# A change to a kernel

A Trainium2 kernel in raw Bass. Each change is traced through the code before it is run; then its result is given, and at the end why.

## The inputs

From the reference program:

~~~python
D_MODEL = 1024
BATCH = 1
SEQ = 1024
DEPTH = 1
N_MEM = 256
ATTN_HEADS = 8
ATTN_KV_HEADS = 2
ATTN_HEAD_DIM = 64
ATTN_WIDTH = ATTN_HEADS * ATTN_HEAD_DIM
ATTN_KV_WIDTH = ATTN_KV_HEADS * ATTN_HEAD_DIM
WINDOW = 128
BLOCK = 128
RET_HEADS = 4
RET_HEAD_DIM = 128
RET_WIDTH = RET_HEADS * RET_HEAD_DIM
RET_CHUNK = 128
MIX_WIDTH = ATTN_WIDTH + RET_WIDTH
IN_COLS = ATTN_WIDTH + 2 * ATTN_KV_WIDTH + 4 * RET_WIDTH
XA_HEADS = 4
XA_HEAD_DIM = D_MODEL // XA_HEADS
D_FF = -(-(8 * D_MODEL) // (3 * 256)) * 256
ROPE_THETA = 10000.0
EPS = 1e-6
kernel_name = "hybrid_swa_retention_memxattn_block"
_drawn_inputs = setup_inputs
def setup_inputs(seed: int = 0) -> dict:
    key = jax.random.key(seed)
    ks = jax.random.split(key, 24)
    f32 = jnp.float32
    def w(k, shape, fan_in):
        return jax.random.normal(k, shape, f32) * (fan_in ** -0.5)
    def gain(k, n):
        return 1.0 + 0.05 * jax.random.normal(k, (DEPTH, n), f32)
    base = 1.0 - jnp.exp2(-5.0 - jnp.arange(RET_HEADS, dtype=f32))
    base_logit = jnp.log(base / (1.0 - base))
    return {
        "x": jax.random.normal(ks[0], (BATCH, SEQ, D_MODEL), f32),
        "mem": jax.random.normal(ks[1], (BATCH, N_MEM, D_MODEL), f32),
        "norm_mix_pre": gain(ks[2], D_MODEL),
        "norm_mix_post": gain(ks[3], D_MODEL),
        "w_in": w(ks[4], (DEPTH, D_MODEL, IN_COLS), D_MODEL),
        "attn_sink": 0.5 * jax.random.normal(ks[5], (DEPTH, ATTN_HEADS), f32),
        "attn_out_norm": gain(ks[6], ATTN_WIDTH),
        "ret_decay_fwd": base_logit[None] + 0.1 * jax.random.normal(ks[7], (DEPTH, RET_HEADS), f32),
        "ret_decay_bwd": base_logit[None] + 0.1 * jax.random.normal(ks[8], (DEPTH, RET_HEADS), f32),
        "ret_gn": gain(ks[9], RET_WIDTH),
        "w_out": w(ks[10], (DEPTH, MIX_WIDTH, D_MODEL), MIX_WIDTH),
        "norm_xa_pre": gain(ks[11], D_MODEL),
        "norm_xa_post": gain(ks[12], D_MODEL),
        "norm_mem": gain(ks[13], D_MODEL),
        "xa_wq": w(ks[14], (DEPTH, D_MODEL, D_MODEL), D_MODEL),
        "xa_wkv": w(ks[15], (DEPTH, D_MODEL, 2 * D_MODEL), D_MODEL),
        "xa_wo": w(ks[16], (DEPTH, D_MODEL, D_MODEL), D_MODEL),
        "norm_ffn_pre": gain(ks[17], D_MODEL),
        "norm_ffn_post": gain(ks[18], D_MODEL),
        "ffn_w_gu": w(ks[19], (DEPTH, D_MODEL, 2 * D_FF), D_MODEL),
        "ffn_w_down": w(ks[20], (DEPTH, D_FF, D_MODEL), D_FF),
    }
def setup_inputs(seed=0):
    import zlib
    import numpy as np
    out = dict(_drawn_inputs(seed))
    spreads = {}
    factors = {'attn_sink': 8.0, 'ret_gn': 2.868}
    for name, (base, spread) in spreads.items():
        noise = np.random.default_rng([zlib.crc32(name.encode()), seed]).standard_normal(out[name].shape)
        drawn = base * np.exp(spread * noise) if base else spread * noise
        out[name] = __import__('jax').numpy.asarray(drawn.astype(out[name].dtype))
    for name, factor in factors.items():
        out[name] = (out[name] * factor).astype(out[name].dtype)
    return out
~~~

## The kernel

This version passes the check below. Parts that the changes do not touch are left out, as marked.

~~~python
from contextlib import ExitStack
import concourse.bass as bass
from concourse import mybir
import numpy as np
F32 = mybir.dt.float32
F32R = mybir.dt.float32r
ALU = mybir.AluOpType
ACT = mybir.ActivationFunctionType
AX = mybir.AxisListType
P = 128
D = 1024
S = 1024
NT = S // P
NK = D // P
N_MEM = 256
NM = N_MEM // P
AH, AKV, AD = 8, 2, 64
G = AH // AKV
RH, RD = 4, 128
# ... lines 20 to 22 left out
MASKED = -1e30
# ... lines 24 to 27 left out
ZP = 8
# ... lines 29 to 32 left out
RING = 4
FG = 256
NG = DFF // FG
U_Z = 0
U_O = U_Z + ZP * NK
U_KV = U_O + 2 * NK
U_Q = U_KV + 4 * NK
U_XO = U_Q + 2 * NK
U_F = U_XO + 2 * NK
U_END = U_F + NG * (NK + 4)
TURNED = dict(x=0, qk=16, c=42, mem=58, h2=62, k=78, h3=82)
ACT_EV = dict(x=0, z=16, qk=80, c=93, o=109, mem=125, h2=129, kv=145, k=153, q=157, xo=173, h3=189, end=205)
# ... lines 45 to 49 left out
I_H2, I_H3, I_END = 18, 34, 50
SEQ = [("post", 0)] + [step for t in range(1, NT) for step in (("post", t), ("pre", t - 1))] + [("pre", NT - 1)]
# ... lines 52 to 57 left out
def H2_HI(t):
    return ACT_EV["h2"] + 6 * (t // 2) + 2 + 2 * (t % 2)
def width(n):
    return (min(n + 2, NT) - max(n - 1, 0)) * P
def host_constants():
# ... lines 63 to 70 left out
    band = np.where(np.abs(off) <= P, 0.0, MASKED).astype(np.float32)
    decay = np.concatenate([np.maximum(diff, 0), np.maximum(-diff, 0),
                            np.broadcast_to(np.concatenate([i + 1, P - i]), (P, 2 * P))], 1).astype(np.float32)
    jv = np.repeat(np.stack([P - 1 - i, i], 1), RH, axis=1).astype(np.float32)
    return {
        "rope_tables": np.ascontiguousarray(np.concatenate([rope(AD), rope(RD)], 1)),
        "band": np.ascontiguousarray(band),
# ... lines 78 to 81 left out
def build(nc, x, mem, norm_mix_pre, norm_mix_post, w_in, attn_sink, attn_out_norm, ret_decay_fwd,
# ... lines 83 to 85 left out
    with ExitStack() as ctx:
        def sb(name, shape, dt=F32):
            return ctx.enter_context(nc.sbuf_tensor(name, shape, dt))
        def sem(name):
            return ctx.enter_context(nc.semaphore(name))
        def overlay(*layouts):
            made = {}
            for n, layout in enumerate(layouts):
                with ExitStack() as inner:
                    use = ctx if n == len(layouts) - 1 else inner
                    for name, shape, dt in layout:
                        made[name] = use.enter_context(nc.sbuf_tensor(name, shape, dt))
            return made
        ident = sb("ident", [P, P])
        band = sb("band", [P, 3 * P])
        raw = sb("raw", [P, RING, 512])
        w_hi = sb("w_hi", [P, RING, 512], F32R)
        w_lo = sb("w_lo", [P, RING, 512], F32R)
        gain_a = sb("gain_a", [P, D])
        gain_b = sb("gain_b", [P, D])
        dtab = sb("dtab", [P, RH, P])
        zero = sb("zero", [P, 1])
        eps = sb("eps", [P, 1])
        one = sb("one", [P, 1])
        sink = sb("sink", [P, AH])
        nsink = sb("nsink", [P, AH])
        dec = sb("dec", [P, 2 * RH])
        dec_t = sb("dec_t", [P, 3, 2 * RH])
        lg = sb("lg", [P, 2 * RH])
        cdec = sb("cdec", [P, 2 * RH])
        vpow = sb("vpow", [P, 2 * RH])
        vtab = sb("vtab", [P, 2 * RH])
        ss = sb("ss", [P, 64])
        rms = sb("rms", [P, 64])
        rstd = sb("rstd", [P, 64])
        wmx = sb("wmx", [P, NT, AH])
        wnm = sb("wnm", [P, NT, AH])
        wds = wmx
        wes = sb("wes", [P, NT, AH])
        wrs = sb("wrs", [P, NT, AH])
        wden = wrs
        wrd = sb("wrd", [P, NT, AH])
        st6 = sb("st6", [P, RH * NT, 6])
        mv = sb("mv", [P, RH * NT, 2])
        rsd = sb("rsd", [P, RH * NT])
        rrs = sb("rrs", [P, RH * NT])
        H = overlay(
            [("t_hi", [P, NK, S], F32R), ("t_lo", [P, NK, S], F32R)],
            [("states", [P, NT, 2, RD], F32), ("qdec", [P, 2, NT, P], F32), ("smt", [P, NT, P], F32)],
            [("qT", [P, G, S], F32), ("kT", [P, S], F32), ("rqT", [P, RH, S], F32), ("rkT", [P, RH, S], F32),
             ("sm", [P, 2, G, 3 * P], F32)],
        )
        t_hi, t_lo, qT, kT, rqT, rkT, sm = (H[n] for n in ("t_hi", "t_lo", "qT", "kT", "rqT", "rkT", "sm"))
# ... lines 139 to 141 left out
        Z = overlay(
            [("z", [P, NT, IN_COLS], F32), ("ropet", [P, 2 * NT * (AD // 2 + RD // 2)], F32),
             ("rope_a", [P, D], F32), ("rope_b", [P, D], F32)],
# ... lines 145 to 148 left out
            [("x1_1", [P, NT, D], F32), ("y_1", [P, NT, D], F32), ("vM_1", [P, NM, D], F32), ("kM_1", [P, NK, N_MEM], F32),
             ("m_hi", [P, NK, N_MEM], F32R), ("m_lo", [P, NK, N_MEM], F32R), ("mem_t", [P, NM, D], F32)],
            [("x1_2", [P, NT, D], F32), ("y_2", [P, NT, D], F32), ("vM_2", [P, NM, D], F32), ("kM_2", [P, NK, N_MEM], F32),
             ("pTx", [P, NM, XH, 512], F32), ("px", [P, 2, XH, N_MEM], F32)],
            [("x1_3", [P, NT, D], F32), ("qX", [P, NK, S], F32)],
            [("x1_5", [P, NT, D], F32), ("y_5", [P, NT, D], F32), ("w_hi2", [P, RING, 512], F32R),
             ("w_lo2", [P, RING, 512], F32R)],
            [("x1_4", [P, NT, D], F32), ("y_4", [P, NT, D], F32), ("f_hi", [P, 2, 2, S], F32R),
             ("f_lo", [P, 2, 2, S], F32R), ("gs", [P, 4, 512], F32)],
            [("x1", [P, NT, D], F32), ("y", [P, NT, D], F32), ("vM", [P, NM, D], F32), ("kM", [P, NK, N_MEM], F32),
             ("free_1", [P, 4096], F32), ("junk", [P, D], F32), ("free_2", [P, D], F32)],
# ... lines 160 to 162 left out
        m_hi, m_lo, mem_t, pTx, px, qX, f_hi, f_lo, gs, x1, y, vM, kM, junk = (
            Z[n] for n in ("m_hi", "m_lo", "mem_t", "pTx", "px", "qX", "f_hi", "f_lo", "gs", "x1", "y", "vM", "kM", "junk"))
        w_hi2, w_lo2 = Z["w_hi2"], Z["w_lo2"]
        kst = mem_t
# ... lines 167 to 173 left out
        w_loaded = [sem(f"w_loaded{i}") for i in range(RING)]
# ... lines 175 to 180 left out
        act_ev = sem("act_ev")
# ... lines 182 to 190 left out
        x1_in = [sem(f"x1_in{t}") for t in range(NT)]
        set_up = sem("set_up")
        summed = sem("summed")
# ... lines 194 to 196 left out
        added = sem("added")
# ... lines 198 to 222 left out
        r_post = sem("r_post")
# ... lines 224 to 249 left out
        def rows(v, lo=0, hi=None):
            return v[0:1, :].partition_broadcast(P) if hi is None else v[0:1, lo:hi].partition_broadcast(P)
        def bank(b, n=512):
            return ps[:, b, 0:n]
# ... lines 254 to 263 left out
        def _(sp):
            def load(u, k, dst, src, first=False):
                if not first:
                    sp.wait_ge(w_split, u + (k - RING + 1))
                sp.dma_start(dst, src).then_inc(w_loaded[k % RING], 16)
# ... lines 269 to 298 left out
            for t in range(NT):
                sp.wait_ge(added, 2 * NT + t + 1)
                sp.dma_start(out_v[t], x1[:, t, :]).then_inc(stored, 16)
            sp.wait_ge(stored, 16 * NT)
        @block.gpsimd
        def _(pool):
            def split(u, u0, k, width, first=False, loads=None, hi=w_hi, lo=w_lo, used=None):
                s = k % RING
                w_used_up = u + (k - RING + 1) if used is None else used
                n = 16 * ((u0 + k) // RING + 1)
                pool.wait_ge(w_loaded[s], n if loads is None else loads * 16 + n)
                if not first:
                    pool.wait_ge(w_used, w_used_up)
                nc.gpsimd.tensor_tensor(hi[:, s, 0:width], raw[:, s, 0:width],
                                        zero[:, 0:1].broadcast_to([P, width]), ALU.add).then_inc(w_rounded, 1)
                pool.wait_ge(w_rounded, u + (k + 1 - (4 * NK if u0 >= U_Q else 0)))
                nc.gpsimd.tensor_tensor(lo[:, s, 0:width], raw[:, s, 0:width], hi[:, s, 0:width].bitcast(F32),
                                        ALU.subtract).then_inc(w_split, 1)
            pool.wait_ge(set_up, 1)
            for k in range(NK):
                split(U_Z, U_Z, k, ZW, k < RING)
            with pool.Fori(1, ZP) as c:
                for k in range(NK):
                    split(c * NK + U_Z, U_Z, k, ZW, loads=c * 2)
# ... lines 323 to 329 left out
            for h in range(RH):
                if h:
                    pool.wait_ge(r_y, NT * h)
                for f in range(2):
# ... lines 334 to 342 stand in the diff
                    pool.wait_ge(mem_rounded, c * NK + (k + 1))
                    nc.gpsimd.tensor_tensor(w_lo[:, s, :], raw[:, s, :], w_hi[:, s, :].bitcast(F32),
                                            ALU.subtract).then_inc(w_split, 1)
# ... lines 346 to 362 stand in the diff
                if k == RING - 1:
                    pool.wait_ge(turned, TURNED["h3"] + 2 * NT)
                    for t in range(NT):
                        nc.gpsimd.memset(y[:, t, :], 0.0).then_inc(y_zero, 1)
            with pool.Fori(0, NG // 2) as i:
                for k in range(24):
                    split(i * 24 + (U_F + NK), U_F + NK, k, 512, loads=i * 6)
            for k in range(4):
                split(U_END - 4, U_END - 4, k, 512)
            add_rows(2 * NT)
        @block.tensor
        def _(pe):
            def transpose_to(b, col, src):
                return nc.tensor.transpose(ps[:, b, col:col + P], src, ident[:, :])
# ... lines 377 to 380 left out
            def product(u, nbanks, width, bank_free, operands, b0=0, nk=NK, done=tile_done):
                for k in range(nk):
                    pe.wait_ge(w_split, u + (k + 1))
                    for t in range(nbanks):
                        if k == 0:
                            bank_free(t)
                        last = three(ps[:, b0 + t, 0:width], *operands(k, t), k == 0, k == nk - 1)
                        if t == nbanks - 1:
                            last.then_inc(w_used, 1)
                        elif k == nk - 1:
                            last.then_inc(done, 1)
            def rows_by_weights(hi, lo, width):
                def operands(k, t):
                    s = k % RING
                    return (hi[:, k, t * P:(t + 1) * P], lo[:, k, t * P:(t + 1) * P],
                            w_hi[:, s, 0:width], w_lo[:, s, 0:width])
                return operands
            def last_piece(u, seen, hi2, lo2):
                for t in range(NT):
                    pe.wait_ge(act_ev, seen + t + 1)
                    for k in range(NK):
                        if t == 0:
                            pe.wait_ge(w_split, u + k + 1)
                        hi, lo = (hi2, lo2) if k < RING else (w_hi, w_lo)
                        last = three(ps[:, t, :], t_hi[:, k, t * P:(t + 1) * P], t_lo[:, k, t * P:(t + 1) * P],
                                     hi[:, k % RING, :], lo[:, k % RING, :], k == 0, k == NK - 1)
                        if t == NT - 1:
                            last.then_inc(w_used, 1)
                        elif k == NK - 1:
                            last.then_inc(tile_done, 1)
# ... lines 411 to 423 left out
            with pe.Fori(0, ZP) as c:
                product(c * NK + U_Z, NT, ZW,
                        lambda t: pe.wait_ge(act_ev, c * NT + (ACT_EV["z"] - NT + t + 1)),
# ... lines 427 to 431 left out
            pe.wait_ge(act_ev, ACT_EV["qk"])
            for i in range(2 * len(groups)):
                src, steps = groups[i // 2]
                pe.wait_ge(roped, steps)
                if i >= 8:
                    if i % 2 == 0:
                        pe.wait_ge(act_ev, ACT_EV["qk"] + (i - 8) // 2 + 1)
# ... lines 439 to 443 left out
            pe.wait_ge(act_ev, ACT_EV["c"])
# ... lines 445 to 533 left out
                    chunk_products(h + 1)
                outputs(h)
            for t in range(NT):
                turn_rows(t, lambda j: z[:, t, (C_Q if j < 4 else C_RQ) + (j % 4) * P:][:, 0:P], 2 * (t % 4),
                          lambda: pe.wait_ge(scaled, NT + t + 1),
# ... lines 539 to 548 stand in the diff
                          lambda half: pe.wait_ge(dve_ev, DVE_EV[stage] + 2 * (t - 2) + half + 1) if t >= 2 else None)
            pe.wait_ge(act_ev, ACT_EV["mem"])
            for t in range(NM):
                turn_rows(t, lambda j: mem_t[:, t, j * P:(j + 1) * P], 4 + 2 * t,
                          lambda: pe.wait_ge(scaled, 2 * NT + t + 1), lambda half: None)
            pe.wait_ge(dve_ev, DVE_EV["h2"])
            for c in range(4):
                product(c * NK + U_KV, NM, 512, lambda t: pe.wait_ge(act_ev, kv_seen(c - 2, t)) if c >= 2 else None,
                        rows_by_weights(m_hi, m_lo, 512), b0=2 * (c % 2))
                turn_tile("h2", 2 * NT + NM, 2 * c)
                turn_tile("h2", 2 * NT + NM, 2 * c + 1)
            pe.wait_ge(act_ev, kv_seen(3, 1))
            for i in range(4):
                for j in range(4):
                    kt, mt = divmod(4 * i + j, NM)
                    last = transpose_to(i, j * P, kst[:, mt, kt * P:(kt + 1) * P])
                last.then_inc(turned, 1)
            pe.wait_ge(dve_ev, DVE_EV["h3"])
            pe.wait_ge(act_ev, ACT_EV["q"])
            def features_by_rows(k, t):
                s, m, half = k % RING, t // 2, t % 2
                return (w_hi[:, s, m * P:(m + 1) * P], w_lo[:, s, m * P:(m + 1) * P],
                        t_hi[:, k, half * 512:(half + 1) * 512], t_lo[:, k, half * 512:(half + 1) * 512])
            with pe.Fori(0, 2) as c:
                product(c * NK + U_Q, NT, 512,
                        lambda t: pe.wait_ge(act_ev, c * NT + (ACT_EV["q"] - NT + t + 1)),
                        features_by_rows)
            pe.wait_ge(act_ev, ACT_EV["xo"])
            def mem_scores(t):
                if t >= 2:
                    pe.wait_ge(x_exp, XH * (t - 1))
                for h in range(XH):
                    o = ps[:, 2 * (t % 2) + h // 2, (h % 2) * N_MEM:(h % 2 + 1) * N_MEM]
                    for kk in range(2):
                        last = nc.tensor.matmul(o, qX[:, 2 * h + kk, t * P:(t + 1) * P], kM[:, 2 * h + kk, :],
# ... lines 584 to 614 left out
            product(U_XO, NT, 512, lambda t: pe.wait_ge(act_ev, ACT_EV["xo"] - NT + t + 1),
                    rows_by_weights(t_hi, t_lo, 512))
            last_piece(U_XO + NK, ACT_EV["xo"], w_hi2, w_lo2)
            pe.wait_ge(act_ev, ACT_EV["h3"])
            for t in range(NT):
                turn_tile("h3", 3 * NT + NM, t)
            pe.wait_ge(dve_ev, DVE_EV["end"])
            def gate_up(u, seen=None):
                def operands(k, t):
                    s, ch, half, up = k % RING, t // 4, t // 2 % 2, t % 2
                    w = slice(up * FG + ch * P, up * FG + (ch + 1) * P)
                    return (w_hi[:, s, w], w_lo[:, s, w],
                            t_hi[:, k, half * 512:(half + 1) * 512], t_lo[:, k, half * 512:(half + 1) * 512])
                product(u, 8, 512, lambda t: None if seen is None else pe.wait_ge(dve_ev, seen + (t + 1)), operands)
            def down(u, buf, low, free):
                pe.wait_ge(f_low, low)
                for c in range(2):
# ... lines 632 to 635 left out
                    product(u + 2 * c, NT, 512, lambda t: pe.wait_ge(dve_ev, free(c, t)), operands, nk=2, done=f_bank)
            gate_up(U_F)
            pe.wait_ge(dve_ev, F_EV)
            with pe.Fori(0, NG // 2) as i:
# ... lines 640 to 653 left out
                    last = three(ps[:, n % 8, :], f_hi[:, (NG - 1) % 2, k, t * P:(t + 1) * P],
                                 f_lo[:, (NG - 1) % 2, k, t * P:(t + 1) * P], w_hi[:, s, :], w_lo[:, s, :], k == 0, k == 1)
                last.then_inc(f_bank, 1)
        @block.scalar
# ... lines 658 to 663 stand in the diff
                                     scale=1.0 / n).then_inc(rooted, 1)
            def hi_parts(n, dst, col):
                for half in range(2):
                    act.wait_ge(turned, n + half + 1)
                    b = turn_bank(n + half)
                    nc.scalar.activation(dst[:, 4 * half:4 * half + 4, col:col + P],
                                         bank(b).rearrange("p (k i) -> p k i", k=4), ACT.Copy).then_inc(act_ev, 1)
            def tile_ready(stage, c, t, nbanks, u):
                if t < nbanks - 1:
                    act.wait_ge(tile_done, c * (nbanks - 1) + (TILES[stage] + t + 1))
                else:
                    act.wait_ge(w_used, u + NK)
            for t in range(NT):
                act.dma_start(z[:, t, 0:D], x_v[t]).then_inc(x_in[t], 16)
# ... lines 678 to 685 left out
            act.dma_start(band[:, :], band_mask).then_inc(band_in, 16)
# ... lines 687 to 689 left out
            for t in range(NT):
                square_root(t, z[:, t, 0:D], z[:, t, D:2 * D], D, lambda: act.wait_ge(x_in[t], 16))
                if t:
                    hi_parts(TURNED["x"] + 2 * (t - 1), t_hi, (t - 1) * P)
            hi_parts(TURNED["x"] + 2 * (NT - 1), t_hi, (NT - 1) * P)
            with act.Fori(0, ZP) as c:
                for t in range(NT):
                    tile_ready("z", c, t, NT, c * NK + U_Z)
                    nc.scalar.activation(z[:, t, bass.ds(c * ZW, ZW)], bank(t, ZW), ACT.Copy).then_inc(act_ev, 1)
            act.wait_ge(scaled, NT)
            act.dma_start(gain_a[:, :], rows(norm_mix_post)).then_inc(ga_in, 16)
            act.wait_ge(act_ev, ACT_EV["qk"])
# ... lines 702 to 706 left out
            for i in range(0, 26, 2):
                act.wait_ge(turned, TURNED["qk"] + i + 1)
                nc.scalar.activation(qk_dst(i), bank(i % 8), ACT.Copy).then_inc(act_ev, 1)
# ... lines 710 to 716 left out
            nc.scalar.activation(dtab[:, :, :], dtab[:, :, :], ACT.Exp).then_inc(dk_a, 1)
# ... lines 718 to 739 left out
            def copy_probs(s, j):
# ... lines 741 to 745 left out
                nc.scalar.activation(pTw[:, j, 0:nk], bank(4 + q % 3, nk), ACT.Copy).then_inc(w_pa, 1)
# ... lines 747 to 759 left out
            def decayed_values(h):
                act.wait_ge(r_kv, NT * h) if h else act.wait_ge(w_tr, G * steps)
                for f in range(2):
                    nc.scalar.activation(vdec[:, :, f, :], z[:, :, C_RV + h * RD:C_RV + (h + 1) * RD], ACT.Copy,
                                         scale=vtab[:, f * RH + h:f * RH + h + 1]).then_inc(r_vd, 1)
            decayed_values(0)
            for h in range(RH):
                if h + 1 < RH:
                    decayed_values(h + 1)
                for b in range(2):
                    act.wait_ge(r_y, NT * h + 4 * (b + 1))
                    nc.scalar.activation(z[:, 4 * b:4 * b + 4, C_RQ + h * RD:C_RQ + (h + 1) * RD],
                                         bank(6 + b).rearrange("p (n e) -> p n e", n=4), ACT.Copy).then_inc(r_yc, 1)
            act.wait_ge(r_qd, 2 * RH)
            act.dma_start(mem_t[:, :, :], mem[0].rearrange("(m p) d -> p m d", p=P)).then_inc(mem_in, 16)
            act.wait_ge(r_bn, 2 * RH * NT)
            nc.scalar.activation(rsd[:, :], mv[:, :, 1], ACT.Sqrt, bias=eps[:, 0:1]).then_inc(r_rt, 1)
            for t in range(NT):
                square_root(NT + t, z[:, t, 0:512], junk_c[:, 0:512], 512, lambda: act.wait_ge(w_a, t + 1))
            for t in range(NT):
                hi_parts(TURNED["c"] + 2 * t, t_hi, t * P)
            act.wait_ge(scaled, 2 * NT)
            act.wait_ge(turned, TURNED["mem"])
            act.dma_start(gain_b[:, :], rows(norm_mem)).then_inc(gb_in, 16)
# ... lines 784 to 790 stand in the diff
            def product_out(stage, u0, dst):
                with act.Fori(0, 2) as c:
# ... lines 793 to 799 stand in the diff
                for _ in range(min(n, 4 * NK - rounds)):
                    u, slot = U_KV + rounds, (U_KV + rounds) % RING
                    act.wait_ge(w_loaded[slot], 16 * (u // RING + 1))
# ... lines 803 to 811 stand in the diff
                    kind, t = seq[i]
                    if kind == "post":
# ... lines 814 to 829 stand in the diff
                    if t == 0:
                        act.wait_ge(tile_done, TILES["kv"] + c + 1)
                    else:
                        act.wait_ge(w_used, U_KV + NK * (c + 1))
                    dst = kst if c < 2 else vM
                    nc.scalar.activation(dst[:, t, (c % 2) * 512:(c % 2 + 1) * 512], bank(2 * (c % 2) + t),
# ... lines 836 to 842 stand in the diff
                nc.scalar.activation(kM[:, 2 * i:2 * i + 2, :], bank(i).rearrange("p (k m) -> p k m", k=2),
                                     ACT.Copy).then_inc(act_ev, 1)
            act.wait_ge(added, NT)
            act.dma_start(gain_a[:, :], rows(norm_xa_post)).then_inc(ga_in, 16)
            act.wait_ge(scaled, 3 * NT + NM)
            act.dma_start(gain_b[:, :], rows(norm_ffn_pre)).then_inc(gb_in, 16)
            product_out("q", U_Q, lambda c, t: qX[:, bass.ds(c * 4 + t // 2, 1), (t % 2) * 512:(t % 2 + 1) * 512])
# ... lines 850 to 858 left out
            for t in range(NT):
# ... lines 860 to 864 left out
                nc.scalar.activation(pTx[:, :, 0:2, (t % 4) * P:(t % 4 + 1) * P],
                                     bank(4).rearrange("p (h m i) -> p m h i", h=2, m=2), ACT.Copy).then_inc(x_pa, 1)
                if t % 4 == 3:
                    half = t // 4
                    for d in range(NK):
# ... lines 870 to 889 stand in the diff
                if t == 0:
                    until(NT - 1, I_H3, junk[:, :], NT)
            act.wait_ge(added, 2 * NT)
            act.dma_start(gain_a[:, :], rows(norm_ffn_post)).then_inc(ga_in, 16)
            def group(g, seen, first=False):
                def silu(p):
                    act.wait_ge(tile_done, g * 7 + (TILES["f"] + 2 * p + 1))
                    if not first:
                        act.wait_ge(f_low, g * 4 + (p - 3))
                    nc.scalar.activation(gs[:, p, :], bank(2 * p), ACT.Silu).then_inc(f_silu, 1)
                def high(p):
                    act.wait_ge(dve_ev, seen + (p + 1))
                    nc.scalar.activation(f_hi[:, buf, p // 2, (p % 2) * 512:(p % 2 + 1) * 512], gs[:, p, :],
                                         ACT.Copy).then_inc(f_high, 1)
# ... lines 904 to 910 left out
                high(3)
            buf = 0
            group(0, DVE_EV["end"], True)
            with act.Fori(0, NG // 2) as i:
                for buf in (1, 0):
                    group(i * 2 + (2 - buf), i * 40 + (F_EV + 20 * (1 - buf)))
            for t in range(NT):
                square_root(I_END + t, y[:, t, :], junk[:, :], D,
                            lambda: act.wait_ge(dve_ev, F_EV + 20 * (NG - 1) + 2 * t + 2))
        @block.vector
        def _(dve):
            def invert(i):
                dve.wait_ge(rooted, i + 1)
                nc.vector.reciprocal(rstd[:, i:i + 1], rms[:, i:i + 1]).then_inc(inverted, 1)
                dve.wait_ge(inverted, i + 1)
            def lo_parts(hi_count, n, hi, lo, col):
                for half in range(2):
                    dve.wait_ge(act_ev, hi_count + half + 1)
                    b = turn_bank(n + half)
                    nc.vector.tensor_tensor(lo[:, 4 * half:4 * half + 4, col:col + P],
                                            bank(b).rearrange("p (k i) -> p k i", k=4),
                                            hi[:, 4 * half:4 * half + 4, col:col + P].bitcast(F32),
                                            ALU.subtract).then_inc(dve_ev, 1)
# ... lines 934 to 937 left out
            for t in range(NT):
                invert(t)
                nc.vector.scalar_tensor_tensor(out=z[:, t, 0:D], in0=z[:, t, 0:D], scalar=rstd[:, t:t + 1],
                                               in1=gain_a[:, :], op0=ALU.mult, op1=ALU.mult).then_inc(scaled, 1)
                if t:
                    lo_parts(ACT_EV["x"] + 2 * (t - 1), TURNED["x"] + 2 * (t - 1), t_hi, t_lo, (t - 1) * P)
            lo_parts(ACT_EV["x"] + 2 * (NT - 1), TURNED["x"] + 2 * (NT - 1), t_hi, t_lo, (NT - 1) * P)
            dve.wait_ge(rope_in, 16)
            n = 0
            for c0, c1, d, cos, sin, pieces in ((C_Q, C_V, AD, cos_a, sin_a, 2), (C_RQ, C_RV, RD, cos_r, sin_r, 6)):
                heads = (c1 - c0) // d
                a = rope_a[:, 0:c1 - c0].rearrange("p (h two d) -> p h two d", h=heads, two=2)
                b = rope_b[:, 0:c1 - c0].rearrange("p (h two d) -> p h two d", h=heads, two=2)
                for t in range(NT):
                    dve.wait_ge(act_ev, ACT_EV["z"] + NT * (pieces - 1) + t + 1)
                    if n:
                        dve.wait_ge(roped, n)
                    v = z[:, t, c0:c1].rearrange("p (h two d) -> p h two d", h=heads, two=2)
                    cb = cos[:, t, :].unsqueeze(1).broadcast_to([P, 2 * heads, d // 2])
                    sb_ = sin[:, t, :].unsqueeze(1).broadcast_to([P, heads, d // 2])
                    nc.vector.tensor_tensor(a.rearrange("p h two d -> p (h two) d"),
                                            v.rearrange("p h two d -> p (h two) d"), cb, ALU.mult).then_inc(roped, 1)
# ... lines 960 to 966 left out
                    for h0, h1, o in outs:
                        nc.vector.tensor_tensor(o[:, :, 0, :], a[:, h0:h1, 0, :], b[:, h0:h1, 0, :],
                                                ALU.subtract).then_inc(roped, 1)
                        nc.vector.tensor_tensor(o[:, :, 1, :], a[:, h0:h1, 1, :], b[:, h0:h1, 1, :],
                                                ALU.add).then_inc(roped, 1)
                    n += 3 + 2 * len(outs)
            for i in range(1, 26, 2):
                dve.wait_ge(turned, TURNED["qk"] + i + 1)
                nc.vector.tensor_copy(qk_dst(i), bank(i % 8)).then_inc(dve_ev, 1)
# ... lines 976 to 982 left out
            for h in range(RH):
# ... lines 984 to 986 left out
                nc.vector.scalar_tensor_tensor(out=dtab[:, h, :], in0=powers[:, 0:P], scalar=lg[:, h:h + 1],
                                               in1=dtab[:, h, :], op0=ALU.mult, op1=ALU.add).then_inc(dk_v, 1)
            nc.vector.tensor_tensor(vtab[:, :], vpow[:, :], lg[:, :], ALU.mult).then_inc(dk_v, 1)
            dve.wait_ge(dk_a, 4)
            nc.vector.tensor_scalar(dtab[:, :, :], dtab[:, :, :], R_SCALE, None, ALU.mult).then_inc(dk_v, 1)
            dve.wait_ge(dk_a, 14)
            nc.vector.tensor_scalar(qtab[:, :, :, :], qtab[:, :, :, :], R_SCALE, None, ALU.mult).then_inc(dk_v, 1)
            def maxima(s):
# ... lines 995 to 997 left out
                for j in range(G):
# ... lines 999 to 1003 left out
                    nc.vector.tensor_tensor_reduce(sm[:, s % 2, j, 0:nk], bank(j, nk), band[:, off:off + nk],
                                                   1.0, -3.0e38, ALU.add, ALU.max, wmx[:, n, h:h + 1]).then_inc(w_max, 1)
# ... lines 1006 to 1010 left out
                nc.vector.tensor_tensor(wds[:, n, hs], sink[:, hs], wnm[:, n, hs], ALU.add).then_inc(w_small, 1)
            def copy_probs(s, j):
# ... lines 1013 to 1017 left out
                nc.vector.tensor_copy(pTw[:, j, 0:nk], bank(4 + q % 3, nk)).then_inc(w_pd, 1)
# ... lines 1019 to 1022 left out
            for s in range(steps):
# ... lines 1024 to 1027 left out
                if s % AKV == AKV - 1:
                    n = s // AKV
                    dve.wait_ge(w_exp, 5 * (s + 1))
                    nc.vector.tensor_tensor(wden[:, n, :], wrs[:, n, :], wes[:, n, :], ALU.add).then_inc(w_den, 1)
# ... lines 1032 to 1035 left out
                    nc.vector.tensor_tensor(z[:, n, C_Q:C_K].rearrange("p (h d) -> p h d", h=AH),
                                            bank(7).rearrange("p (h d) -> p h d", h=AH),
                                            wrd[:, n, :].unsqueeze(2).broadcast_to([P, AH, AD]), ALU.mult).then_inc(w_a, 1)
            def decay_scores(h):
                for b in range(2):
# ... lines 1041 to 1043 left out
                    nc.vector.tensor_tensor(smt[:, 4 * b:4 * b + 4, :], bank(b).rearrange("p (n i) -> p n i", n=4),
                                            dtab[:, h, :].unsqueeze(1).broadcast_to([P, 4, P]), ALU.mult).then_inc(r_sm, 1)
            def recurrences(h):
                k = 14 * h
                for i in range(NT - 1):
                    for f, n in ((0, i), (1, NT - 1 - i)):
# ... lines 1050 to 1054 left out
                        else:
                            dve.wait_ge(r_scan, k - 1)
                            nc.vector.scalar_tensor_tensor(out=dst, in0=states[:, n, f, :],
                                                           scalar=cdec[:, f * RH + h:f * RH + h + 1], in1=prod,
                                                           op0=ALU.mult, op1=ALU.add).then_inc(r_scan, 1)
                        k += 1
            def statistics(h):
                k = 2 * NT * h
                for n in range(NT):
                    dve.wait_ge(r_yc, 2 * h + n // 4 + 1)
                    nc.vector.bn_stats(st6[:, h * NT + n, :], z[:, n, C_RQ + h * RD:C_RQ + (h + 1) * RD]).then_inc(r_bn, 1)
                for n in range(NT):
                    dve.wait_ge(r_bn, k + n + 1)
                    nc.vector.bn_aggr(mv[:, h * NT + n, :], st6[:, h * NT + n, :]).then_inc(r_bn, 1)
# ... lines 1069 to 1080 left out
            for t in range(NT):
# ... lines 1082 to 1095 left out
                if t:
                    lo_parts(ACT_EV["c"] + 2 * (t - 1), TURNED["c"] + 2 * (t - 1), t_hi, t_lo, (t - 1) * P)
            lo_parts(ACT_EV["c"] + 2 * (NT - 1), TURNED["c"] + 2 * (NT - 1), t_hi, t_lo, (NT - 1) * P)
            dve.wait_ge(gb_in, 48)
            for m in range(NM):
                invert(2 * NT + m)
# ... lines 1102 to 1109 stand in the diff
                    invert(i0 + i)
                    r = rstd[:, i0 + i:i0 + i + 1]
                    if kind == "post":
                        after_product(t, r, added0, fresh)
                    else:
                        nc.vector.scalar_tensor_tensor(out=y[:, t, :], in0=x1[:, t, :], scalar=r, in1=gain_b[:, :],
                                                       op0=ALU.mult, op1=ALU.mult).then_inc(scaled, 1)
            posts = 0
            def after_product(t, r, added0, fresh):
                nonlocal posts
# ... lines 1120 to 1139 stand in the diff
            def mem_max(t):
                dve.wait_ge(x_sc, t + 1)
                b = 2 * (t % 2)
                nc.vector.tensor_reduce(wmx[:, t, 0:XH],
                                        ps[:, b:b + 2, :].rearrange("p b (h m) -> p (b h) m", h=2), AX.X,
# ... lines 1145 to 1148 left out
            for t in range(NT):
# ... lines 1150 to 1154 left out
                nc.vector.tensor_tensor(px[:, t % 2, :, :], px[:, t % 2, :, :],
                                        wrd[:, t, 0:XH].unsqueeze(2).broadcast_to([P, XH, N_MEM]),
# ... lines 1157 to 1160 left out
                nc.vector.tensor_copy(pTx[:, :, 2:4, (t % 4) * P:(t % 4 + 1) * P],
                                      bank(5).rearrange("p (h m i) -> p m h i", h=2, m=2)).then_inc(x_pd, 1)
                if t % 4 == 3:
                    half = t // 4
                    for d in range(NK):
                        dve.wait_ge(x_hi, NK * half + d + 1)
                        c = slice(half * 512, (half + 1) * 512)
                        nc.vector.tensor_tensor(t_lo[:, d, c], bank(6 + d % 2), t_hi[:, d, c].bitcast(F32),
# ... lines 1169 to 1171 left out
            norm_stage(I_H3, "h3", NT, False)
            def group(g, u):
                def prod(p):
# ... lines 1175 to 1179 left out
                    nc.vector.tensor_tensor(gs[:, p, :], gs[:, p, :], bank(2 * p + 1), ALU.mult).then_inc(dve_ev, 1)
# ... lines 1181 to 1193 left out
            def accumulate(d, u, before):
                for c in range(2):
                    for t in range(NT):
# ... lines 1197 to 1203 left out
                        nc.vector.tensor_tensor(v, bank(t), v, ALU.add).then_inc(dve_ev, 1)
# ... lines 1205 to 1215 left out
            for t in range(NT + 2):
                if t < NT:
                    for c in range(2):
# ... lines 1219 to 1221 left out
                        nc.vector.tensor_tensor(v, bank((2 * t + c) % 8), v, ALU.add).then_inc(dve_ev, 1)
# ... lines 1223 to 1249 left out
~~~

## The check

Each version is built for the chip and then run in the instruction-level simulator with its race detector on. The run must end, and the outputs must be finite and agree with the reference within bounds. A version can fail by a data race, a semaphore race, a deadlock, NaN or inf, wrong values, a read of memory that it has not written, or a refusal by the build. The simulator fills memory that was never written with NaN and refuses most reads of bytes that still belong to an earlier tile. The race detector takes semaphore waits and drains, with what follows from them, as order. Queue order serves between TensorE's matmuls and transposes, except in the row-tile case below; on another engine it does not order a compute instruction's write after an earlier compute instruction's read, whatever the distance. It also counts as data races, when nothing orders them, two engines on one PSUM bank and 32-partition quadrant, reads included; two matmuls from different row tiles of one tiling mode into one bank and quadrant; and two Pool instructions in which different Q7 cores both read or both write the same 16 partitions, the cores being counted from each operand's start partition. A wait on an engine's compute instruction covers its earlier compute instructions. Most reads of SBUF or PSUM bytes last written under another tensor's name are refused, padding included.

## Change 1, to the kernel above

~~~diff
--- before.py
+++ after.py
@@ -334,9 +334,22 @@
                     nc.gpsimd.tensor_tensor(qdec[:, f, :, :], rqT[:, h, :].rearrange("p (n i) -> p n i", n=NT),
                                             qtab[:, h, f, :].unsqueeze(1).broadcast_to([P, NT, P]),
                                             ALU.mult).then_inc(r_qd, 1)
-            with pool.Fori(0, 2) as c:
+            def output_units(u0):
                 for k in range(NK):
-                    split(c * NK + U_O, U_O, k, 512, loads=c * 2)
+                    split(u0, u0, k, 512)
+                for k in range(RING):
+                    split(u0 + NK, u0 + NK, k, 512, hi=w_hi2, lo=w_lo2, used=u0 + RING)
+                for k in range(RING, NK):
+                    split(u0 + NK, u0 + NK, k, 512, used=u0 + k + 1)
+            def add_rows(n0):
+                for t in range(NT):
+                    pool.wait_ge(r_post, n0 + t + 1)
+                    if n0 == 0:
+                        pool.wait_ge(x1_in[t], 16)
+                    nc.gpsimd.tensor_tensor(x1[:, t, :], x1[:, t, :], y[:, t, :], ALU.add).then_inc(added, 1)
+            pool.wait_ge(summed, 2 * NT + NM)
+            output_units(U_O)
+            add_rows(0)
             with pool.Fori(0, 4) as c:
                 for k in range(NK):
                     s = k % RING
@@ -346,17 +359,7 @@
             with pool.Fori(0, 2) as c:
                 for k in range(NK):
                     split(c * NK + U_Q, U_Q, k, 512, loads=c * 2)
-            for k in range(NK):
-                split(U_XO, U_XO, k, 512)
-            u = U_XO + NK
-            for k in range(RING):
-                split(u, u, k, 512, hi=w_hi2, lo=w_lo2, used=U_XO + RING)
-            for k in range(RING, NK):
-                split(u, u, k, 512, used=U_XO + k + 1)
-            def add_rows(n0):
-                for t in range(NT):
-                    pool.wait_ge(r_post, n0 + t + 1)
-                    nc.gpsimd.tensor_tensor(x1[:, t, :], x1[:, t, :], y[:, t, :], ALU.add).then_inc(added, 1)
+            output_units(U_XO)
             add_rows(NT)
             for k in range(NK):
                 split(U_F, U_F, k, 512)
@@ -539,10 +542,9 @@
                           lambda half: pe.wait_ge(dve_ev, DVE_EV["c"] + 2 * (t - 4) + half + 1) if t >= 4 else (
                               pe.wait_ge(r_yc, 2 * RH)))
             pe.wait_ge(dve_ev, DVE_EV["mem"])
-            with pe.Fori(0, 2) as c:
-                product(c * NK + U_O, NT, 512,
-                        lambda t: pe.wait_ge(act_ev, c * NT + (ACT_EV["o"] - NT + t + 1)),
-                        rows_by_weights(t_hi, t_lo, 512))
+            product(U_O, NT, 512, lambda t: pe.wait_ge(act_ev, ACT_EV["o"] - NT + t + 1),
+                    rows_by_weights(t_hi, t_lo, 512))
+            last_piece(U_O + NK, ACT_EV["o"], w_hi2, w_lo2)
             def turn_tile(stage, n0, t):
                 turn_rows(t, lambda j: y[:, t, j * P:(j + 1) * P], 4 + 2 * (t % 2),
                           lambda: pe.wait_ge(scaled, n0 + t + 1),
@@ -658,6 +660,9 @@
         def _(act):
             def square_root(i, src, scratch, n, ready):
                 ready()
+                if scratch is None:
+                    scratch = dtab[:, :, :].rearrange("p h i -> p (h i)").unsqueeze(1).broadcast_to([P, 2, 512])
+                    src = src.rearrange("p (two d) -> p two d", two=2)
                 nc.scalar.activation(scratch, src, ACT.Square, accum_out=ss[:, i:i + 1]).then_inc(summed, 1)
                 act.wait_ge(summed, i + 1)
                 nc.scalar.activation(rms[:, i:i + 1], ss[:, i:i + 1], ACT.Sqrt, bias=eps[:, 0:1],
@@ -784,7 +789,7 @@
             for t in range(NT):
                 act.dma_start(x1[:, t, :], x_v[t]).then_inc(x1_in[t], 16)
             for m in range(NM):
-                square_root(2 * NT + m, mem_t[:, m, :], kM[:, 0:4, :].rearrange("p a b -> p (a b)"), D,
+                square_root(2 * NT + m, mem_t[:, m, :], None, D,
                             lambda: act.wait_ge(mem_in, 16))
             act.wait_ge(scaled, 2 * NT + NM)
             act.dma_start(gain_b[:, :], rows(norm_xa_pre)).then_inc(gb_in, 16)
@@ -793,7 +798,7 @@
                     for t in range(NT):
                         tile_ready(stage, c, t, NT, c * NK + u0)
                         nc.scalar.activation(dst(c, t), bank(t), ACT.Copy).then_inc(act_ev, 1)
-            product_out("o", U_O, lambda c, t: y[:, t, bass.ts(c, 512)])
+            done = 0
             rounds = 0
             def round_units(n):
                 nonlocal rounds
@@ -803,9 +808,6 @@
                     act.wait_ge(w_used, u - RING + 1)
                     nc.scalar.activation(w_hi[:, slot, :], raw[:, slot, :], ACT.Copy).then_inc(mem_rounded, 1)
                     rounds += 1
-            round_units(4)
-            for m in range(NM):
-                hi_parts(TURNED["mem"] + 2 * m, m_hi, m * P)
             def sums(seq, i0, items, scratch, added0, extra=0):
                 for i in items:
                     round_units(extra)
@@ -814,16 +816,31 @@
                         square_root(i0 + i, y[:, t, :], scratch, D, lambda: None)
                     else:
                         square_root(i0 + i, x1[:, t, :], scratch, D, lambda: act.wait_ge(added, added0 + t + 1))
-            scratch = kM[:, 0:4, :].rearrange("p a b -> p (a b)")
-            act.wait_ge(act_ev, ACT_EV["h2"])
-            done = 0
             def until(t, i0, scr, added0, extra=0):
                 nonlocal done
                 end = SEQ.index(("pre", min(t, NT - 1))) + 1
                 sums(SEQ, i0, range(done, end), scr, added0, extra)
                 done = max(done, end)
-            until(1, I_H2, scratch, 0, 1)
-            round_units(NK - rounds)
+            def last_piece_out(stage, i0, scr, added0):
+                nonlocal done
+                u0 = U_O if stage == "o" else U_XO
+                for t in range(NT):
+                    tile_ready(stage, 0, t, NT, u0)
+                    nc.scalar.activation(y[:, t, 0:512], bank(t), ACT.Copy).then_inc(act_ev, 1)
+                done = 0
+                for t in range(NT):
+                    tile_ready(stage, 1, t, NT, u0 + NK)
+                    nc.scalar.activation(y[:, t, 512:1024], bank(t), ACT.Copy).then_inc(act_ev, 1)
+                    act.wait_ge(act_ev, ACT_EV[stage] + NT + t + 1)
+                    end = SEQ.index(("pre", t - 1)) + 1 if t else 1
+                    sums(SEQ, i0, range(done, end), scr, added0)
+                    done = end
+            last_piece_out("o", I_H2, None, 0)
+            round_units(4)
+            for m in range(NM):
+                hi_parts(TURNED["mem"] + 2 * m, m_hi, m * P)
+            until(NT - 1, I_H2, None, 0)
+            round_units(4)
             for c in range(4):
                 round_units(4)
                 for t in range(NM):
@@ -836,7 +853,6 @@
                                          ACT.Copy).then_inc(act_ev, 1)
                 for t in (2 * c, 2 * c + 1):
                     hi_parts(TURNED["h2"] + 2 * t, t_hi, t * P)
-                    until(t + 2, I_H2, scratch, 0, 2 * (t % 2))
                 round_units(NK * (c + 2) - rounds)
             for i in range(4):
                 act.wait_ge(turned, TURNED["k"] + i + 1)
@@ -870,20 +886,6 @@
                         act.wait_ge(x_pv, NK * half + d + 1)
                         nc.scalar.activation(t_hi[:, d, half * 512:(half + 1) * 512], bank(6 + d % 2),
                                              ACT.Copy).then_inc(x_hi, 1)
-            def last_piece_out(stage, i0, scr, added0):
-                nonlocal done
-                u0 = {"xo": U_XO}[stage]
-                for t in range(NT):
-                    tile_ready(stage, 0, t, NT, u0)
-                    nc.scalar.activation(y[:, t, 0:512], bank(t), ACT.Copy).then_inc(act_ev, 1)
-                done = 0
-                for t in range(NT):
-                    tile_ready(stage, 1, t, NT, u0 + NK)
-                    nc.scalar.activation(y[:, t, 512:1024], bank(t), ACT.Copy).then_inc(act_ev, 1)
-                    act.wait_ge(act_ev, ACT_EV[stage] + NT + t + 1)
-                    end = SEQ.index(("pre", t - 1)) + 1 if t else 1
-                    sums(SEQ, i0, range(done, end), scr, added0)
-                    done = end
             last_piece_out("xo", I_H3, junk[:, :], NT)
             for t in range(NT):
                 hi_parts(TURNED["h3"] + 2 * t, t_hi, t * P)
@@ -1102,8 +1104,6 @@
                 nc.vector.scalar_tensor_tensor(out=mem_t[:, m, :], in0=mem_t[:, m, :],
                                                scalar=rstd[:, 2 * NT + m:2 * NT + m + 1], in1=gain_b[:, :],
                                                op0=ALU.mult, op1=ALU.mult).then_inc(scaled, 1)
-            for m in range(NM):
-                lo_parts(ACT_EV["mem"] + 2 * m, TURNED["mem"] + 2 * m, m_hi, m_lo, m * P)
             def norm_steps(i0, items, added0, fresh):
                 for i in items:
                     kind, t = SEQ[i]
@@ -1120,20 +1120,18 @@
                 posts += 1
                 nc.vector.scalar_tensor_tensor(out=y[:, t, :], in0=y[:, t, :], scalar=r, in1=gain_a[:, :],
                                                op0=ALU.mult, op1=ALU.mult).then_inc(r_post, 1)
-                if fresh:
-                    dve.wait_ge(r_post, posts)
-                    dve.wait_ge(x1_in[t], 16)
-                    nc.vector.tensor_tensor(x1[:, t, :], x1[:, t, :], y[:, t, :], ALU.add).then_inc(added, 1)
             def norm_stage(i0, stage, added0, fresh):
-                done = 0
-                for t in range(-1, NT):
-                    if t >= 0:
-                        base = H2_HI(t) if stage == "h2" else ACT_EV["h3"] + 2 * t
-                        lo_parts(base, TURNED[stage] + 2 * t, t_hi, t_lo, t * P)
-                    ahead = t + 2 if stage == "h2" else NT + t - 1
-                    end = SEQ.index(("pre", min(ahead, NT - 1))) + 1
-                    norm_steps(i0, range(done, end), added0, fresh)
-                    done = max(done, end)
+                done = len(SEQ) - 1
+                norm_steps(i0, range(done), added0, fresh)
+                if stage == "h2":
+                    for m in range(NM):
+                        lo_parts(ACT_EV["mem"] + 2 * m, TURNED["mem"] + 2 * m, m_hi, m_lo, m * P)
+                else:
+                    lo_parts(ACT_EV["h3"], TURNED["h3"], t_hi, t_lo, 0)
+                norm_steps(i0, range(done, done + 1), added0, fresh)
+                for t in range(stage == "h3", NT):
+                    base = H2_HI(t) if stage == "h2" else ACT_EV["h3"] + 2 * t
+                    lo_parts(base, TURNED[stage] + 2 * t, t_hi, t_lo, t * P)
             dve.wait_ge(ga_in, 32)
             dve.wait_ge(gb_in, 64)
             norm_stage(I_H2, "h2", 0, True)
~~~

### Trace

1. The hunks in order.
- Pool: the U_O Fori becomes `output_units(U_O)`, which uses w_hi2/w_lo2. It is preceded by a wait on `summed` and followed by `add_rows(0)`. `output_units(U_XO)` replaces the same lines written out.
- PE: the `o` Fori becomes `product` plus `last_piece`, over banks 0-7.
- Act: `square_root` gains a None scratch, which is dtab broadcast with step 0. The mem squares use it.
- Act: `product_out("o")` is removed, `last_piece_out` moves up and serves "o", and the round_units, hi_parts and until calls are reordered.
- Act: `until` leaves the kv loop.
- DVE: mem lo_parts move into `norm_stage`, the x1 add leaves `after_product`, and the `norm_stage` order is rewritten.

2. Pool unit counts. U_O = 64, U_KV = 80, U_Q = 112.
- `split(64,64,0)`: n = 16*(16+1) = 272, w_used wait 61, w_rounded wait 65. The old c=0 trip gives the same.
- Second piece, u=72, k=0: n = 16*19 = 304, and the old form gave 4*16 more from loads=c*2 at c=1 than its base of 272, so 304 if c*2*16 = 32. It does: 272+32 = 304.
- w_rounded 73 carries no 4*NK offset, since 72 < 112.
- k=7: n = 16*20 = 320, w_used 72.

3. Is a w_hi slot overwritten too early? For k=4, unit 76 writes slot 0, last held by unit 68 because units 72-75 went to w_hi2. Its wait is `used=u0 + k + 1` = 69, which is exactly unit 68 used. For k=7 the wait is 72, for unit 71. Raw slots are guarded by the loader's w_split wait. This holds.

4. What lies under w_hi2 and w_lo2? In floats of Z, x1 is 0-8191, y 8192-16383, w_hi2 16384-18431 and w_lo2 18432-20479. z rows are 2816 long, so row 6 starts at 16896 and row 7 at 19712. Both lie partly under the new buffers, and PE reads them in the c transposes. Pool has `pool.wait_ge(summed, 2 * NT + NM)`. Act reaches summed 17 and 18 only after `act.wait_ge(scaled, 2 * NT)` and `act.wait_ge(turned, TURNED["mem"])` = 58, which is every c transpose. DVE's earlier z work and PE's reads are thereby covered. Under the last names, w_hi2 is vM and w_lo2 is kM. The old mem squares used kM as scratch, but the new ones do not touch it, and no "o" scratch remains there.

5. Does that wait close a cycle? summed 18 needs mem_in, whose DMA waits `r_qd` 8. Pool increments r_qd before the wait. turned 58 needs c-stage work only, no U_O split. There is no cycle.

6. dtab as scratch. Its last readers are DVE's decay_scores, which precede the scaled increments that act has waited for. Successive Square writes are separated by `act.wait_ge(summed, i + 1)`. The output is [P,2,512] with step 0 on the outer dimension, and src is rearranged to the same shape. The operand is in SBUF, dim 0 is the partition, and there are few dimensions. The accumulator adds along the free extent, so 1024 squares go into one value. Repeated names in one destination are warned of for DMA; for an ACTIVATE the Trainium skill does not say. The value left in dtab is never read in the printed lines. Some builder risk remains here.

7. PE and act on "o".
- First product: bank waits are 109-8+t+1 = 102..109, as in the old c=0 trip.
- `last_piece(72, 109, ...)`: t=0 waits act_ev 110, then w_split 73..80; t=7 waits 117. Act raises 110..117 when copying the first half, so bank t is free.
- Act second half: t=0 waits tile_done 7+TILES+1, and last_piece increments once per tile t<7 at k=7. t=7 waits w_used 80, which the eight increments of tile 7 reach.
- act_ev ends at 125 = ACT_EV["mem"].
- Before squaring, `act.wait_ge(act_ev, ACT_EV[stage] + NT + t + 1)` gives 118+t, covering both halves of y[t].

8. SEQ interleaving. post t sits at 2t-1 (post 0 at 0), pre t-1 at 2t, pre 7 at 15. Act does item 0 at t=0, items 1-2 at t=1 and 13-14 at t=7, so done = 15. At t=1, pre 0 waits added 1. Pool's add 0 needs r_post 1; DVE needs rooted 19, already issued. Pool must have left output_units: its last wait, w_used 72, was met by the first product, and the loads wait on w_split only. At t=7, pre 6 waits added 7, which is reached likewise. DVE's `norm_steps(i0, range(15))` meets the same order.

9. Next come mem and item 15.
- Act `round_units(4)`: u=80..83 wait w_used 77..80, met at the end of last_piece. w_hi slot 0 last held unit 76, counted 77.
- hi_parts for mem wait turned 59..62. PE starts them at act_ev 125 into banks 4-7, which act has emptied.
- DVE mem lo_parts follow item 14 and wait act_ev 126..129.
- Act `until(7)` does item 15 on added 8, and pool's add 7 needs r_post 8 from item 13. DVE's item 15 follows its mem lo_parts, which need only act's earlier hi_parts. No cycle forms.

10. The second `round_units(4)`: u=84 waits w_used 81. PE's kv product k=0 needs DVE_EV["h2"] (mem lo_parts) and w_split 81, from pool after add_rows(0). Pool's add 7 does not depend on this wait. In the loop, c=0 takes rounds to 12 (u=88 needs w_used 85, same product), then `NK * (c + 2) - rounds` takes them to 16. u=92 needs 89, from product c=1, which starts after turn_tile 0 and 1; these need scaled 19 and 20, from items 2 and 4. At c=3 the cap of 32 applies. act_ev per trip is 2+4 = 6, agreeing with H2_HI.

11. The moved x1 add. Pool waits r_post t+1 and, for n0 = 0, `x1_in[t]`. DVE's pre reads x1 and rewrites y[t] after invert, whose rooted comes from act behind `added`. So pool's read of y and write of x1 are ordered before both. add_rows(NT) rereads x1 on Pool: r_post 9 follows act's xo squares, issued after act's wait for added 8, so the write is covered. DVE's h2 reads of x1 precede r_post 9 too. gain_a's reload waits added 8, which implies r_post 8. The adds use equal full partition ranges, so each Q7 core stays on its own rows.

12. DVE h3: range(15), lo_parts tile 0, item 15, then `range(stage == "h3", NT)` from 1. The old ahead = NT+t-1 gave this same sequence. For h2 the range starts at 0. Both lo_parts totals are unchanged. Act's h3 `until` after hi_parts of tile 0 matches.

13. Later overlays. vM is written at c=2 after kv w_used waits, long past last_piece's reads of w_hi2; kM likewise. The h2 scratch never touches junk, so kst in mem_t is safe. `done` is defined before the nested functions name it nonlocal.

14. Weighing: no fault was found. The riskiest new access is Pool's write of w_hi2/w_lo2 over z rows 6 and 7, closed by `pool.wait_ge(summed, 2 * NT + NM)`. The step-0 ACTIVATE output is the remaining doubt about the build. The forecast is a pass.

Verdict before the run: it passes the check (chance of passing: 86 in 100).

### Result

The version was refused by the build.

~~~text
AssertionError: Activation output 0 (dtab): the access pattern [[512, 128], [0, 2], [1, 512]] ([step, count] pairs, steps in elements) names some elements more than once. No semaphore wait can go between two writes of one instruction, and bass does not define which of them stays (an accumulating DMA loses additions). Name each element once, or split the instruction into several, each waiting for the one before to complete.
  line 1245, in kernel: build(nc, *args)
  line 659, in build: @block.scalar
  line 792, in _: square_root(2 * NT + m, mem_t[:, m, :], None, D,
  line 666, in square_root: nc.scalar.activation(scratch, src, ACT.Square, accum_out=ss[:, i:i + 1]).then_inc(summed, 1)
~~~

## Trying a fix

The build refuses the `Square` ACTIVATE called for the mem sums with scratch `None`. Its output pattern [[512, 128], [0, 2], [1, 512]] is 128 partitions of `dtab`, then a count of 2 at step 0 over 512 elements, so each element is named twice. The change set this off by adding the `None` branch to `square_root`; step 6 saw the repetition but let it pass. `last_piece_out("o", I_H2, None, 0)` and `until(NT - 1, I_H2, None, 0)` make the same slip. A repair needs 1024 distinct floats. Before Pool passes `summed` 18, `kM` is free. While `w_lo2` lies under `kM`, the first 1024 floats of `free_1` are free, since `m_hi` is written there only later. Item 15 comes after `m_hi` is written but also after `w_used` 80, so `kM` is free again.

~~~diff
--- before.py
+++ after.py
@@ -661,7 +661,4 @@
             def square_root(i, src, scratch, n, ready):
                 ready()
-                if scratch is None:
-                    scratch = dtab[:, :, :].rearrange("p h i -> p (h i)").unsqueeze(1).broadcast_to([P, 2, 512])
-                    src = src.rearrange("p (two d) -> p two d", two=2)
                 nc.scalar.activation(scratch, src, ACT.Square, accum_out=ss[:, i:i + 1]).then_inc(summed, 1)
                 act.wait_ge(summed, i + 1)
@@ -790,5 +787,5 @@
                 act.dma_start(x1[:, t, :], x_v[t]).then_inc(x1_in[t], 16)
             for m in range(NM):
-                square_root(2 * NT + m, mem_t[:, m, :], None, D,
+                square_root(2 * NT + m, mem_t[:, m, :], kM[:, 0:4, :].rearrange("p a b -> p (a b)"), D,
                             lambda: act.wait_ge(mem_in, 16))
             act.wait_ge(scaled, 2 * NT + NM)
@@ -836,9 +833,9 @@
                     sums(SEQ, i0, range(done, end), scr, added0)
                     done = end
-            last_piece_out("o", I_H2, None, 0)
+            last_piece_out("o", I_H2, Z["free_1"][:, 0:D], 0)
             round_units(4)
             for m in range(NM):
                 hi_parts(TURNED["mem"] + 2 * m, m_hi, m * P)
-            until(NT - 1, I_H2, None, 0)
+            until(NT - 1, I_H2, kM[:, 0:4, :].rearrange("p a b -> p (a b)"), 0)
             round_units(4)
             for c in range(4):
~~~

Every `Square` now names each output element once. Pool's `summed` wait orders its `w_lo2` writes after the mem scratch; act's `summed` waits order `m_hi` after the `free_1` scratch, and `w_used` 80 orders item 15 after the last `w_lo2` read. No space or count changes. The `free_1` range lies over z row 7, whose printed uses end before `scaled` 16 and `turned` 58. The remaining risk is a fault in the reordered stages that the refusal hid. Chance of passing: 85 in 100.

The patched version passed the check.

The run confirms that distinct outputs pass the build and the check; the patched version was not run on a chip. The patch cures the fault for the check. It gives up `dtab` as scratch and takes `kM` back for the mem sums and item 15. "A repair needs 1024 distinct floats" is too strong: two squares of 512 could share one 512-float scratch, with a wait between them and their sums added. That nothing else uses the `free_1` range while the "o" sums run rests partly on left-out lines, and only the passing run bears it out. No run tested the three hunks apart.

## Why change 1 failed

The deciding rule is the builder's: one instruction must name each output element once, because no wait can go between its own two writes. That the squares are never read, and only `accum_out` matters, does not exempt the main output. Before the change, the mem and h2 squares went to `kM[:, 0:4, :]`, four rows of `N_MEM` floats, as many distinct elements as a source row has.

On a chip. The build refuses this version, so no program exists and nothing reaches a chip.

The trace in hindsight. Step 6 went wrong. It described the operand exactly, "The output is [P,2,512] with step 0 on the outer dimension", and recalled that the warning about repeated destination elements concerns DMA. It left the repetition as "Some builder risk", and step 14 repeated the doubt and still forecast a pass. The printed code shows the conflict: dtab is `[P, RH, P]`, 512 floats, against a source row of D = 1024, so a single output of that size had to repeat.

Two smaller slips change nothing. Step 2 says the old form gave "4*16 more" and then uses 32; 32 is right, from loads = 2 at c = 1. Step 4 names only z rows 6 and 7 under the second weight buffers, but row 5 runs from 14080 to 16895, so its last 512 floats lie under `w_hi2` too. Row 6, from 16896 to 19711, lies wholly under the two buffers, not partly. The same `summed` wait covers them.

To carry over. When a scratch output is made to fit with `broadcast_to`, compare its distinct elements with the source count: the builder refuses an Activation output that names an element twice, even one that nobody reads.
